# A change to a kernel

A Trainium2 kernel in Tile. Each change is traced through the code before it is run; then its result is given, and at the end why.

## The inputs

From the reference program:

~~~python
D_MODEL = 1024
BATCH = 1
SEQ = 512
DEPTH = 1
MIX_WIDTH = D_MODEL
NSA_WIDTH = MIX_WIDTH // 2
NSA_HEAD_DIM = 64
NSA_HEADS = NSA_WIDTH // NSA_HEAD_DIM
NSA_KV_HEADS = 2
NSA_GROUP = NSA_HEADS // NSA_KV_HEADS
NSA_KV_WIDTH = NSA_KV_HEADS * NSA_HEAD_DIM
CMP_STRIDE = 16
CMP_BLOCK = 2 * CMP_STRIDE
CMP_HIDDEN = 4 * NSA_HEAD_DIM
SEL_BLOCK = 64
N_SELECT = 16
WINDOW = 512
Q_BLOCK = 128
FORCED_SCORE = 1.0e4
MLSTM_WIDTH = MIX_WIDTH - NSA_WIDTH
MLSTM_HEADS = 4
MLSTM_V_DIM = MLSTM_WIDTH // MLSTM_HEADS
MLSTM_QK_DIM = MLSTM_V_DIM // 2
MLSTM_QK_WIDTH = MLSTM_HEADS * MLSTM_QK_DIM
MLSTM_CHUNK = 64
CONV_WIDTH = 4
REL_BUCKETS = 32
REL_MAX_DISTANCE = 128
MEM_TOKENS = 256
XATTN_HEADS = 4
XATTN_HEAD_DIM = D_MODEL // XATTN_HEADS
D_FF = -(-8 * D_MODEL // (3 * 256)) * 256
NORM_EPS = 1e-6
NEG_INF = -1.0e30
IN_WIDTH = sum(IN_SIZES)
IN_OFFSETS = tuple(int(o) for o in np.cumsum(IN_SIZES)[:-1])
DEPTH_2 = 2
N_A = DEPTH_2 // 2
N_B = DEPTH_2 - N_A
N_HEADS = 16
def setup_inputs(seed=0):
    out = dict(first_inputs(seed))
    for name, value in second_inputs(seed + 1).items():
        if name != "x":
            out[name + "_2"] = value
    return out
def setup_inputs(seed=0):
    import zlib
    import numpy as np
    out = dict(_drawn_inputs(seed))
    spreads = {}
    factors = {'cmp_pos_k': 8.0,
     'cmp_pos_v': 6.615,
     'conv_b': 5.522,
     'mlstm_norm': 3.57,
     'mix_norm_post': 3.404,
     'xattn_norm_pre': 4.263,
     'mem_norm': 2.747,
     'xattn_norm_post': 4.194,
     'ffn_norm_pre': 3.757,
     'ffn_norm_post': 5.925,
     'ffn1_norm_2': 8.0,
     'mix_norm_2': 8.0,
     'ffn2_norm_2': 8.0,
     'conv_b_pw1_2': 59.51,
     'conv_b_dw_2': 53.205,
     'conv_ln_g_2': 45.592,
     'conv_ln_b_2': 64.0,
     'conv_b_pw2_2': 61.584,
     'kv_norm_2': 26.468,
     'final_norm_2': 8.698}
    for name, (base, spread) in spreads.items():
        noise = np.random.default_rng([zlib.crc32(name.encode()), seed]).standard_normal(out[name].shape)
        drawn = base * np.exp(spread * noise) if base else spread * noise
        out[name] = __import__('jax').numpy.asarray(drawn.astype(out[name].dtype))
    for name, factor in factors.items():
        out[name] = (out[name] * factor).astype(out[name].dtype)
    return out
~~~

## The kernel

This version passes the check below. Parts that the changes do not touch are left out, as marked.

~~~python
import math
from contextlib import ExitStack
import numpy as np
import concourse.bass as bass
import concourse.tile as tile
from concourse import mybir
from concourse._compat import with_exitstack
F32 = mybir.dt.float32
F32R = mybir.dt.float32r
AF = mybir.ActivationFunctionType
ALU = mybir.AluOpType
P = 128
S = 512
D = 1024
KT = D // P
NT = S // P
DFF = 2816
FT = DFF // P
FH = FT // 2
MEM = 256
NEG = -1.0e30
FLOOR = 1.0e29
NSA_H = 8
BUCKETS = 32
CMP_N = 31
BW = 640
WB = (3, 4)
LAG = 3
XORDER = "Q0 Q1 Q2 P3 Q3 P4 S0 P5 S1 V0 Q4 Q5 P6 S2 V1 Q6 P7 Q7 S3 V2 V3"
WHOLE = slice(0, S)
HALVES = (slice(0, S // 2), slice(S // 2, S))
VECS = [
    ("mix_norm_pre", 8), ("mix_norm_post", 8), ("xattn_norm_pre", 8), ("mem_norm", 8),
    ("xattn_norm_post", 8), ("ffn_norm_pre", 8), ("ffn_norm_post", 8),
    ("ffn1_norm_0", 8), ("ffn1_norm_1", 8), ("mix_norm_0", 8), ("mix_norm_1", 8),
# ... lines 36 to 44 left out
VW = _o
@with_exitstack
def kernel_body(ctx: ExitStack, tc: tile.TileContext, t: dict, out: bass.AP, stop=None):
    nc = tc.nc
    const = ctx.enter_context(tc.tile_pool(name="const", bufs=1))
    act_p = ctx.enter_context(tc.tile_pool(name="act_p", bufs=1))
    wp = ctx.enter_context(tc.tile_pool(name="wp", bufs=3))
    dramp = ctx.enter_context(tc.tile_pool(name="dramp", bufs=1, space=bass.MemoryType.DRAM))
    uid = [0]
    def nm(s):
        uid[0] += 1
        return f"{s}_{uid[0]}"
    psum = ctx.enter_context(tc.tile_pool(name="psum", bufs=1, space=bass.MemoryType.PSUM))
    banks = {"mm": 2, "sc": 3, "tr": 2, "po": 1}
    turn = {"mm": ["mm", "tr", "mm", "tr", "po"], "at": ["sc"]}
    def ps_tile(tag):
        return psum.tile([P, 512], F32, tag=tag, bufs=banks[tag], name=nm(tag))
    def next_tile(kind):
        turn[kind].append(turn[kind].pop(0))
        return ps_tile(turn[kind][-1])
    def mm_tile():
        return next_tile("mm")
    def at_tile():
        return next_tile("at")
    def f32(ap):
        return ap.bitcast(F32)
    nhalf = const.tile([P, 4], F32, name="nhalf")
    nc.gpsimd.memset(nhalf, -0.5)
    nc.scalar.activation(const.tile([P, 4], F32, name="warm0"), nhalf, AF.Copy)
    vec = const.tile([P, VW], F32, name="vec")
    nc.scalar.dma_start(vec, t["vecs"])
    def load_x():
        xa = act_p.tile([P, KT, S], F32, name=nm("x"), tag="x")
        return xa, [xa[:, j] for j in range(KT)]
# ... lines 79 to 81 left out
    for j in range(KT):
        nc.sync.dma_start(x[j], t["xT"][j * P : (j + 1) * P, :])
        if j == KT - 2:
            w_next.append(wp.tile([P, D], F32, tag="wraw", bufs=WB[0], name="w_next"))
            nc.sync.dma_start(w_next[0], t["w_in_f"][1])
        if j == 0:
            w_first = wp.tile([P, D], F32, tag="wraw", bufs=WB[0], name="w_first")
# ... lines 89 to 91 left out
    ident = const.tile([P, P], F32, name="ident")
    nc.sync.dma_start(ident, t["ident"])
    tri = const.tile([P, P], F32, name="tri")
    nc.sync.dma_start(tri, t["tri"])
    t_strict = const.tile([P, P], F32, name="t_strict")
    nc.sync.dma_start(t_strict, t["tri_strict"])
    ones = const.tile([P, P], F32, name="ones")
    nc.vector.memset(ones, 1.0)
    def v(name, j):
        o = VOFF[name] + j
        return vec[:, o : o + 1]
# ... lines 103 to 116 left out
    def load_w(ap, width, raw=None, pieces=1, hp=1):
        if raw is None:
            raw = wp.tile([P, width], F32, tag="wraw", bufs=WB[0], name=nm("wraw"))
            nc.sync.dma_start(raw, ap)
        hi = wp.tile([P, width], F32R, tag="whi", bufs=WB[1], name=nm("whi"))
        lo = wp.tile([P, width], F32R, tag="wlo", bufs=WB[1], name=nm("wlo"))
        split(raw, hi, lo, pieces=pieces, hp=hp)
        return hi, lo
    def mm3(ps, lh, ll, rh, rl, start, stop):
        nc.tensor.matmul(ps, lh, rh, start=start, stop=False)
        nc.tensor.matmul(ps, lh, rl, start=False, stop=False)
        nc.tensor.matmul(ps, ll, rh, start=False, stop=stop)
    chain = []
    pe_order = ExitStack()
    def tick():
        if chain:
            chain[0][0] -= 1
            if chain[0][0] == 0:
                chain.pop(0)[1]()
    def order_pe():
        pe_order.enter_context(tc.manual_schedule(engines={mybir.EngineType.PE}))
    def free_pe():
        while chain:
            chain.pop(0)[1]()
        pe_order.close()
    def proj(ps, w, xs, ts=WHOLE):
        projs([(ps, w)], xs, ts)
    def projs(sets, xs, ts):
        for k in range(KT):
            sl = slice(k * P, (k + 1) * P)
            for ps, (hi, lo) in sets:
                mm3(ps[:, ts], hi[:, sl], lo[:, sl], xs[k][0][:, ts], xs[k][1][:, ts], k == 0, k == KT - 1)
                tick()
    def square_acc(src, j, state, ts=WHOLE, apart=False, eng=nc.gpsimd):
        if j == KT - 1 and apart:
            if "last" not in state:
                state["last"] = act_p.tile([P, S], F32, tag="sqlast", name=nm("sqlast"))
            nc.scalar.activation(state["last"][:, ts], src[:, ts], AF.Square)
            return
        sq = act_p.tile([P, S], F32, tag="sq", bufs=2, name=nm("sq"))
# ... lines 157 to 159 left out
        elif j == 1:
            state["acc"] = act_p.tile([P, S], F32, tag="sqacc", name=nm("sqacc"))
# ... lines 162 to 164 left out
    def inv_rms(state, eps=1e-6, ts=WHOLE, psum_only=False):
        if not state:
            for j in range(KT):
                square_acc(x[j], j, state, eng=nc.vector)
        sums = rms_sums(state, eps, ts)
        rt, pb = rms_rows(sums, ts)
        if psum_only:
            return rt, pb
        rb = act_p.tile([P, S], F32, tag="rb", bufs=2, name=nm("rb"))[:, : ts.stop - ts.start]
        nc.vector.tensor_copy(rb, pb)
        return rt, rb
    def rms_sums(state, eps, ts):
# ... lines 177 to 183 left out
        ms = act_p.tile([P, 4], F32, tag="ms", bufs=2, name=nm("ms"))
# ... lines 185 to 187 left out
        rt = act_p.tile([P, 4], F32, tag="rt", bufs=3, name=nm("rt"))
        nc.gpsimd.tensor_tensor(rt[:, :n], ms[:, :n], nhalf[:, :n], ALU.pow)
        return rt
    def rms_rows(rt, ts):
        n = (ts.stop - ts.start) // P
        pb = at_tile()
        for i in range(n):
            nc.tensor.transpose(pb[:, i * P : (i + 1) * P], rt[:, i : i + 1].to_broadcast([P, P]), ident)
        return rt, pb[:, : n * P]
    def split_x(j, gname):
        h = act_p.tile([P, S], F32R, tag=f"xh{j}", name=nm(f"xh{j}"))
        lo = act_p.tile([P, S], F32R, tag=f"xl{j}", name=nm(f"xl{j}"))
        split(x[j], h, lo, v(gname, j))
        return h, lo
    def post_norm_add(y, state, nxt):
        st2, xs = {}, []
        for j in range(KT):
            xs.append([act_p.tile([P, S], F32R, tag=f"x{q}{j}", name=nm(f"x{q}{j}")) for q in "hl"])
        def step(ts):
            sums = []
            def finish():
                _, rb = rms_rows(sums[0], ts)
                with tc.manual_schedule(engines={mybir.EngineType.DVE}):
                    for i in range(KT + LAG):
                        if i < KT:
                            nc.vector.tensor_tensor(y[i][:, ts], y[i][:, ts], rb, ALU.mult)
                            nc.gpsimd.tensor_tensor(x[i][:, ts], x[i][:, ts], y[i][:, ts], ALU.add)
                        if i >= LAG:
                            j = i - LAG
                            split(x[j][:, ts], xs[j][0][:, ts], xs[j][1][:, ts], v(nxt, j))
            chain.append([5, lambda: sums.append(rms_sums(state, 1e-6, ts))])
            chain.append([5, finish])
        return xs, st2, step
    def ffn(fp, xs, st, wg, wu, wd, out_cb, head=0, tail=0, step=None):
        r = []
        def up(p, pg, pu):
# ... lines 224 to 226 left out
            gr = fp.tile([P, S], F32, tag="gr", bufs=2, name=nm("gr"))
            nc.vector.tensor_tensor(gr, pg, rb, ALU.mult)
            nc.scalar.activation(gr, gr, AF.Silu)
            su = fp.tile([P, S], F32, tag="su", bufs=2, name=nm("su"))
            nc.vector.tensor_tensor(su, pu, rb, ALU.mult)
            nc.vector.tensor_tensor(su, su, gr, ALU.mult)
            hh = fp.tile([P, S], F32R, tag=f"hh{p}", name=nm("hh"))
            hl = fp.tile([P, S], F32R, tag=f"hl{p}", name=nm("hl"))
            split(su, hh, hl)
            return hh, hl
        def down(half, n, ws, pd, h, ts=WHOLE):
            for k in range(FH):
                hi, lo = ws[k // 6]
                sl = slice(k % 6 * P, (k % 6 + 1) * P)
                mm3(pd[:, ts], hi[:, sl], lo[:, sl], h[k][0][:, ts], h[k][1][:, ts], k == 0, k == FH - 1)
                tick()
        for half in range(2):
# ... lines 244 to 246 left out
            pss = [(mm_tile(), mm_tile()) for n in range(nh)]
            for ts in HALVES:
                for n in range(nh):
                    projs(list(zip(pss[n], ws[n])), xs, ts)
# ... lines 251 to 263 left out
            def load_down(n):
                return [load_w(wd[half, n][:, a * P : b * P], (b - a) * P) for a, b in ((0, 6), (6, FH))]
# ... lines 266 to 272 left out
            if nt:
                order_pe()
            for ts in HALVES:
                for n in ws:
                    down(half, n, ws[n], pds[n], h, ts)
                    out_cb(half, n, pds[n], ts)
                if nt and step:
                    step(ts)
    def linear_out(xs, w, cb, tail=0, step=None):
        for n in range(KT - tail):
            wt = load_w(w[n], D)
            ps = mm_tile() if n % 2 else at_tile()
            proj(ps, wt, xs)
            cb(n, ps, WHOLE)
        ws = {n: load_w(w[n], D) for n in range(KT - tail, KT)}
        pss = {n: mm_tile() if n % 2 else at_tile() for n in ws}
        if tail:
            order_pe()
        for ts in HALVES:
            for n in ws:
                proj(pss[n], ws[n], xs, ts)
                cb(n, pss[n], ts)
            if step:
                step(ts)
    def dump():
        for j in range(KT):
            nc.sync.dma_start(out[j * P : (j + 1) * P, :], x[j])
    def open_pool(name, side, **kw):
        st_ = ExitStack()
        return st_, st_.enter_context(tc.tile_pool(name=name, bufs=1, side=side, **kw))
# ... lines 303 to 312 left out
    def feat(i):
        w = raw0.pop() if raw0 else load_w(t["w_in_f"][i], D, w_next.pop() if w_next else None, 2, 2)
        ps = mm_tile()
        proj(ps, w, xs)
        return ps
# ... lines 318 to 324 left out
    relb = bq.tile([BUCKETS + 1, NSA_H], F32, name="relb")
    nc.vector.memset(relb[BUCKETS : BUCKETS + 1, :], NEG)
    nc.sync.dma_start(relb[0:BUCKETS, :], t["rel_bias_T"])
    onehot = bq.tile([P, 1024], F32, tag="Xh", name="onehot")[0 : BUCKETS + 1, 0:BW]
    nc.sync.dma_start(onehot, t["onehot"])
    flip = bq.tile([P, 2, 64], F32, tag="hidT", name="flip").rearrange("p a b -> p (a b)")
    nc.sync.dma_start(flip, t["flip"])
    urow = bq.tile([P, 1024], F32, tag="Xl", name="urow")[0:NSA_H, 0:BW]
# ... lines 333 to 337 left out
    uscr = dramp.tile([NSA_H, BW], F32, name="uscr")
# ... lines 339 to 349 left out
    rb = act_p.tile([P, S], F32, tag="rb", bufs=2, name=nm("rb"))
    nc.vector.tensor_copy(rb, got[1])
    for ps, nme in zip(first, ("kc", "vc")):
        X = cq.tile([P, 2, 544], F32, name=f"X{nme}")
# ... lines 354 to 360 left out
    gsum = mp.tile([P, S], F32, name="gsum")
    nc.vector.tensor_tensor(gsum, ps, rb, ALU.mult)
    gsig = cq.tile([32, S], F32, name="gsig")
    nc.scalar.activation(gsig, gsum[0:32], AF.Sigmoid)
    _, T = load_x()
    def bias_tile(h):
        b = uscr[h : h + 1, 0:1]
        tf = mp.tile([P, 516], F32, tag=f"smo{h % 4}", name=nm("tf"))[:, :S]
        nc.scalar.dma_start(tf, bass.AP(tensor=b.tensor, offset=b.offset, ap=[[1, P], [1, S]]))
        pf = at_tile()
        nc.tensor.matmul(pf, flip, tf, start=True, stop=True)
        nc.scalar.activation(T[h], pf, AF.Copy, scale=-1.0)
    kz = {}
    for bi, br in enumerate(("slc", "win")):
        ps = feat(3 + bi) if bi else raw4
        for kv in range(2):
            z = na.tile([P, S], F32, name=f"kz_{br}{kv}")
# ... lines 378 to 382 left out
    kcz = na.tile([P, P], F32, name="kcz")
    nc.gpsimd.memset(kcz, 0.0)
    vbd = na.tile([P, P], F32, name="vbd")
    nc.gpsimd.memset(vbd, 0.0)
    w2 = cq.tile([P, 2, 2, P], F32, name="w2")
    nc.sync.dma_start(w2, t["cmp_w2"])
    def cmp_hidden(which, nme):
        X = cmpx[nme]
        Xp = cq.tile([P, 16, 2, 32], F32, tag="Xp", name=nm("Xp"))
# ... lines 392 to 397 left out
        Xh = cq.tile([P, 16, 64], F32R, tag="Xh", name=nm("Xh"))
        Xl = cq.tile([P, 16, 64], F32R, tag="Xl", name=nm("Xl"))
# ... lines 400 to 409 left out
    def cmp_out(which, ph):
        hid = cq.tile([64, 256], F32, tag="hid", name=nm("hid"))
# ... lines 412 to 415 left out
        hidT = cq.tile([P, 2, 64], F32, tag="hidT", name=nm("hidT"))
# ... lines 417 to 431 left out
    for p in range(4):
        ps = feat(5 + p)
        q = na.tile([P, S], F32, name=f"qn{p}")
# ... lines 435 to 440 left out
    ig = act_p.tile([P, S], F32, tag="sq", bufs=2, name="ig")[0:4]
    fg = act_p.tile([P, S], F32, tag="sq", bufs=2, name="fg")[0:4]
# ... lines 443 to 445 left out
    ab = act_p.tile([P, S], F32, tag="sqacc", name="ab")[0:4]
# ... lines 447 to 450 left out
    Fc = act_p.tile([P, S], F32, tag="rb", bufs=2, name="Fc")[0:4]
    nc.vector.tensor_tensor_scan(Fc, ones[0:4, 0:1].to_broadcast([4, S]), fg, 0.0, ALU.mult, ALU.add)
    nc.vector.tensor_tensor(ig, ig, Fc, ALU.subtract)
    nM = act_p.tile([P, S], F32, tag="sqlast", name="nM")
# ... lines 455 to 462 left out
    Gt = mp.tile([P, NT, 4], F32, name="Gt")
    emt = mp.tile([P, NT, 4], F32, name="emt")
# ... lines 465 to 467 left out
    gtok = na.tile([P, NT, 24], F32, name="gtok")
# ... lines 469 to 472 left out
    def token_tiles(chunks, wd, xs_, ntok, cb, ws=None):
        per = 1024 // wd
        ws = ws or [load_w(c, 1024) for c in chunks]
        for i in range(ntok):
            ps = mm_tile()
            ts_ = slice(i * P, (i + 1) * P)
            for k in range(KT):
                hi, lo = ws[k // per]
                sl = slice((k % per) * wd, (k % per + 1) * wd)
                mm3(ps[:, :wd], xs_[k][0][:, ts_], xs_[k][1][:, ts_], hi[:, sl], lo[:, sl], k == 0, k == KT - 1)
                tick()
            cb(i, ps[:, :wd])
    vnsa = na.tile([P, NT, 256], F32, name="vnsa")
# ... lines 486 to 489 left out
    nw_s, nw = open_pool("nw", "right")
    ymix = []
    turn["mm"] = ["mm"]
    Pc = [nw.tile([P, P], F32, name=f"Pc{i}") for i in range(NT)]
    for i in range(NT):
        nc.gpsimd.memset(Pc[i], 0.0)
    def coef(sums, h, br, floor):
        sc = nw.tile([P, NT], F32, tag="coef", bufs=4, name=nm("coef"))
        if floor:
            nc.vector.tensor_scalar(sums, sums, 1e-30, None, ALU.max)
        nc.vector.reciprocal(sc, sums)
        nc.vector.tensor_tensor(sc, sc, gtok[:, :, 3 * h + br], ALU.mult)
        return sc
    def softmax_rows(ps, bias, ptile, sm, masked):
        nmx = nw.tile([P, 1], F32, tag="nmx", bufs=8, name=nm("nmx"))
        nc.vector.tensor_tensor_reduce(masked, ps, bias, 1.0, FLOOR, ALU.add, ALU.min, nmx)
        nc.scalar.activation(ptile, masked, AF.Exp, bias=nmx, scale=-1.0, accum_out=sm)
    def nsa_cmp(p):
        heads = (p, 4 + p)
        cs_ = [nw.tile([P, NT], F32, tag=f"cs{hx}", bufs=2, name=nm("cs")) for hx in range(2)]
        for i in range(NT):
# ... lines 511 to 513 left out
            for hx, h in enumerate(heads):
                c0 = 415 - 128 * i
                msk = nw.tile([P, 32], F32, tag="cmsk", bufs=4, name=nm("cmsk"))
                softmax_rows(sc[:, 32 * hx : 32 * hx + n_i], T[h][:, c0 : c0 + 16 * (n_i - 1) + 1 : 16],
                             Pc[i][:, 32 * hx : 32 * hx + n_i], cs_[hx][:, i : i + 1], msk[:, :n_i])
        for hx, h in enumerate(heads):
            cf = coef(cs_[hx], h, 0, True)
            for i in range(NT):
                seg = Pc[i][:, 32 * hx : 32 * hx + 32]
                nc.gpsimd.tensor_scalar(seg, seg, cf[:, i : i + 1], 1.0, ALU.mult, ALU.mult)
    def nsa_cmp_out(p):
        po = ps_tile("po")
        ptc = ps_tile("tr")
        for i in range(NT):
            nc.tensor.transpose(ptc[:, i * P : (i + 1) * P], Pc[i], ident)
        PcT = nw.tile([P, S], F32, tag="PcT", name=nm("PcT"))
        nc.vector.tensor_copy(PcT, ptc)
        nc.tensor.matmul(po, vbd, PcT, start=True, stop=False)
        return po
    def nsa_scores(p, bi, hx):
        br, h = ("slc", "win")[bi], p + 4 * hx
        sums = nw.tile([P, NT], F32, tag="sums", bufs=4, name=nm("sums"))
        Ps = []
        for i in range(NT):
            L = (i + 1) * P
            sc = ps_tile("sc")
            nc.tensor.matmul(sc[:, :L], qn[p][:, i * P : (i + 1) * P], kz[br, hx][:, :L], start=True, stop=True)
            pt_ = nw.tile([P, L], F32, tag=f"P{i}", bufs=3, name=nm("P"))
            softmax_rows(sc[:, :L], T[h][:, S - L :], pt_, sums[:, i : i + 1], pt_)
            Ps.append(pt_)
        cf = coef(sums, h, 1 + bi, False)
        for i in range(NT):
            nc.gpsimd.tensor_scalar(Ps[i], Ps[i], cf[:, i : i + 1], 1.0, ALU.mult, ALU.mult)
        return Ps
    def nsa_transpose(hx, Ps):
        pt = nw.tile([P, 1280], F32, tag=f"PT{hx}", name=nm("PT"))
        o = 0
        for js in ((0,), (1,), (2, 3)):
            tr = ps_tile("tr")
            c = 0
            for j in js:
                for i in range(j, NT):
                    nc.tensor.transpose(tr[:, c : c + P], Ps[i][:, j * P : (j + 1) * P], ident)
                    c += P
            if js[0] == 0:
                nc.vector.tensor_copy(pt[:, o : o + c], tr[:, :c])
            else:
                nc.scalar.activation(pt[:, o : o + c], tr[:, :c], AF.Copy)
            o += c
        return pt
    def nsa_values(po, bi, PT):
        o = 0
        for j in range(NT):
            n = S - j * P
            for hx in range(2):
                c0 = bi * 128 + hx * 64
                nc.tensor.matmul(po[64 * hx : 64 * hx + 64, j * P :], vnsa[:, j, c0 : c0 + 64],
                                 PT[hx][:, o : o + n], start=False, stop=bi == 1 and j == NT - 1)
            o += n
    units = [(p, bi, hx) for p in range(4) for bi in range(2) for hx in range(2)]
    live, PT, po = {}, {}, None
    nsa_cmp(0)
    for u in range(len(units) + 1):
        if u < len(units):
            live[u] = nsa_scores(*units[u])
        if u:
            p, bi, hx = units[u - 1]
            if bi == 0 and hx == 0:
                po = nsa_cmp_out(p)
            PT[hx] = nsa_transpose(hx, live.pop(u - 1))
            if hx == 1:
                nsa_values(po, bi, PT)
                if bi == 1:
                    yh = yn.tile([P, S], F32R, name=f"ynh{p}")
                    yl = yn.tile([P, S], F32R, name=f"ynl{p}")
                    split(po, yh, yl)
                    ymix.append((yh, yl))
            elif bi == 1 and p < 3:
                nsa_cmp(p + 1)
    qkm = []
    for c in range(4):
        ps = feat(9 + c)
        u = mp.tile([P, 516], F32, tag="smo3", name=nm("cu"))[:, : 3 + S]
        nc.gpsimd.memset(u[:, 0:3], 0.0)
        nc.vector.tensor_tensor(u[:, 3:], ps, rb, ALU.mult)
        a = mp.tile([P, 516], F32, tag=f"smo{c % 2}", name=nm("ca"))[:, :S]
        cw = VOFF["conv_w"] + 4 * c
        nc.vector.tensor_scalar(a, u[:, 0:S], vec[:, cw : cw + 1], None, ALU.mult)
        for k in range(1, 4):
            nc.vector.scalar_tensor_tensor(a, u[:, k : k + S], vec[:, cw + k : cw + k + 1], a, ALU.mult, ALU.add)
        if c < 2:
            zs = []
            for hf in range(2):
                z = mp.tile([P, S], F32, name=f"qm{c}{hf}")
                nc.gpsimd.memset(z[64 - 64 * hf : 128 - 64 * hf], 0.0)
                r = slice(64 * hf, 64 * hf + 64)
                nc.scalar.activation(z[r], a[r], AF.Silu, bias=v("conv_b", c)[r])
                zs.append(z)
            qkm.append(zs)
        else:
            z = mp.tile([P, S], F32, name=f"km{c}")
            nc.scalar.activation(z, a, AF.Silu, bias=v("conv_b", c))
            qkm.append(z)
    vml = mp.tile([P, NT, 4, 130], F32, name="vml")
    nc.gpsimd.memset(vml[:, :, :, 128:130], 1.0)
    for g in range(2):
        token_tiles([t["w_in_mv"][g, c] for c in range(2)], 256, xs, NT,
                    lambda i, ps, g=g: nc.scalar.activation(
                        vml[:, i, 2 * g : 2 * g + 2, 0:128], ps.rearrange("p (h d) -> p h d", h=2), AF.Copy,
                        scale=rt[:, i : i + 1]))
    smo = []
    for h in range(4):
        ps = feat(13 + h)
        z = mp.tile([P, 516], F32, tag=f"smo{h}", name=nm("smo"))[:, :S]
        nc.vector.tensor_tensor(z, ps, rb, ALU.mult)
        smo.append(z)
    nw_s.close()
    na_s.close()
    kv_s, kvm = open_pool("kvm", "right")
    kmem = [kvm.tile([P, MEM], F32, name=f"kmem{n}") for n in range(KT)]
    vmem = [kvm.tile([P, D], F32, name=f"vmem{i}") for i in range(2)]
    mm_s, mq = open_pool("mq", "right")
    mst, ms_ = {}, []
    for c in range(2):
        mraw = wp.tile([P, 4, MEM], F32, tag="wraw", bufs=WB[0], name=nm("memT"))
        nc.sync.dma_start(mraw, t["memT"][c].rearrange("p (k s) -> p k s", k=4))
        for k in range(4):
            j = 4 * c + k
            if j % 2 == 0:
                h2 = act_p.tile([P, 2, MEM], F32R, tag=f"xh{j // 2}", name=nm("memh"))
                l2 = act_p.tile([P, 2, MEM], F32R, tag=f"xl{j // 2}", name=nm("meml"))
            h, lo = h2[:, j % 2], l2[:, j % 2]
            split(mraw[:, k], h, lo, v("mem_norm", j))
            square_acc(mraw[:, k], j, mst, slice(0, MEM))
            ms_.append((h, lo))
    mrt, mrb = inv_rms(mst, ts=slice(0, MEM))
    lp_s, lp = open_pool("lp", "left")
    selh = lp.tile([P, 4, P], F32, name="selh")
    nc.gpsimd.memset(selh, 0.0)
    nc.scalar.dma_start(selh[0:4], t["selh"])
    for hp in range(2):
        As = {}
        for h in (2 * hp, 2 * hp + 1):
            pb = ps_tile("tr")
            nc.tensor.matmul(pb, selh[:, h], nM, start=True, stop=True)
            Mb = lp.tile([P, NT, P], F32, tag="Mb", name=nm("Mb"))
            pbv = pb.rearrange("p (i c) -> p i c", i=4)
            nc.vector.tensor_tensor(Mb, pbv, tri.unsqueeze(1).to_broadcast([P, NT, P]), ALU.add)
            for j in range(NT):
                n = S - j * P
                sc = ps_tile("sc")
                nc.tensor.matmul(sc[:, :n], qkm[2 + hp][:, j * P : (j + 1) * P], qkm[hp][h % 2][:, j * P :],
                                 start=True, stop=True)
                W = lp.tile([P, n], F32, tag=f"Wm{h % 2}{j}", name=nm("Wm"))
                nc.scalar.activation(W[:, 0:P], Mb[:, j], AF.Exp, bias=Gt[:, j, h : h + 1])
                if n > P:
                    nc.scalar.activation(W[:, P:], pb[:, (j + 1) * P :], AF.Exp, bias=Gt[:, j, h : h + 1])
                nc.vector.scalar_tensor_tensor(W, sc[:, :n], 0.125, W, ALU.mult, ALU.mult)
                As[h, j] = W
        yt = lp.tile([P, NT, 2, P], F32, tag="yt", name=nm("yt"))
        for i in range(NT):
            pn = ps_tile("sc").rearrange("p (h d) -> p h d", h=2)
            for hx in range(2):
                h = 2 * hp + hx
                for j in range(i + 1):
                    nc.tensor.matmul(pn[:, hx, 0:130], As[h, j][:, (i - j) * P : (i - j + 1) * P], vml[:, j, h],
                                     start=j == 0, stop=j == i)
            dn = lp.tile([P, 2], F32, tag="dn", bufs=4, name=nm("dn"))
            sq_ = lp.tile([P, 2], F32, tag="sqs", bufs=4, name=nm("sqs"))
            nsq = lp.tile([P, P], F32, tag="nsq", bufs=2, name=nm("nsq"))
            nc.scalar.activation(dn, pn[:, :, 128], AF.Abs)
            for hx in range(2):
                nc.scalar.activation(nsq, pn[:, hx, 0:P], AF.Square, accum_out=sq_[:, hx : hx + 1])
            nc.vector.tensor_tensor(dn, dn, emt[:, i, 2 * hp : 2 * hp + 2], ALU.max)
            nc.vector.scalar_tensor_tensor(dn, dn, 1e-6, dn, ALU.mult, ALU.mult)
            nc.vector.scalar_tensor_tensor(dn, sq_, 1.0 / 128, dn, ALU.mult, ALU.add)
            nc.gpsimd.tensor_tensor(dn, dn, nhalf[:, 0:2], ALU.pow)
            for hx in range(2):
                nc.vector.tensor_scalar(yt[:, i, hx], pn[:, hx, 0:P], dn[:, hx : hx + 1], None, ALU.mult)
        for hx in range(2):
            h = 2 * hp + hx
            nc.scalar.activation(smo[h], smo[h], AF.Sigmoid)
            tr = ps_tile("tr")
            for i in range(NT):
                nc.tensor.transpose(tr[:, i * P : (i + 1) * P], yt[:, i, hx], ident)
            nc.vector.tensor_tensor(smo[h], smo[h], tr, ALU.mult)
            yh = act_p.tile([P, S], F32R, tag=f"xh{4 + h}", name=nm("yh"))
            yl = act_p.tile([P, S], F32R, tag=f"xl{4 + h}", name=nm("yl"))
            split(smo[h], yh, yl, v("mlstm_norm", h))
            ymix.append((yh, yl))
    lp_s.close()
    ml_s.close()
    def mem_keys(n):
        w = load_w(t["w_xk"][n], D)
        ps = mm_tile()
        proj(ps, w, ms_, slice(0, MEM))
        nc.vector.tensor_tensor(kmem[n], ps[:, :MEM], mrb, ALU.mult)
    def mem_values(g, ws=None):
        token_tiles([t["w_xv"][g, c] for c in range(2)], 256, ms_, 2,
                    lambda i, ps: nc.scalar.activation(vmem[i][:, g * 256 : (g + 1) * 256], ps, AF.Copy,
                                                       scale=mrt[:, i : i + 1]), ws)
    for n in range(KT):
        mem_keys(n)
    for g in range(4):
        mem_values(g)
    xa, x = load_x()
    for j in range(KT):
        nc.sync.dma_start(x[j], t["xT"][j * P : (j + 1) * P, :])
    yp_s, yp = open_pool("yp", "left")
    y = [yp.tile([P, S], F32, name=f"y{j}") for j in range(KT)]
    yst = {}
    def y_cb(gname):
        def cb(n, ps, ts):
            square_acc(ps, n, yst, ts, True)
            nc.scalar.activation(y[n][:, ts], ps[:, ts], AF.Copy, scale=v(gname, n))
        return cb
    xs, st, norm = None, None, None
    def mix_step(ts):
        nonlocal xs, st, norm
        if norm is None:
            xs, st, norm = post_norm_add(y, yst, "xattn_norm_pre")
        norm(ts)
    linear_out(ymix, t["w_out"], y_cb("mix_norm_post"), 3, mix_step)
    yp_s.close()
    yn_s.close()
    mm_s.close()
    turn.update(mm=["mm", "tr"], at=["sc", "sc", "sc", "po"])
    if stop == "mix":
        dump()
        kv_s.close()
        return
    xp_s, xp = open_pool("xp", "left")
    qp_s, qp = open_pool("qp", "right")
    oh = []
    def x_proj(n):
        if n < head:
            ps = pss[n]
        else:
            wt = load_w(t["w_xq"][n], D)
            ps = mm_tile() if n % 2 else at_tile()
            proj(ps, wt, xs)
        return ps
    def x_query(n, ps):
        d = n % 2
        qf = qp.tile([P, S], F32, tag="qf", bufs=2, name=nm("qf"))
        nc.vector.scalar_tensor_tensor(qf, ps, 1.0 / 16.0, rb, ALU.mult, ALU.mult)
        h = qp.tile([P, S], F32R, tag=f"qxh{d}", bufs=2, name=nm("qxh"))
        lo = qp.tile([P, S], F32R, tag=f"qxl{d}", bufs=2, name=nm("qxl"))
        split(qf, h, lo)
        qx[n] = (h, lo)
    def x_scores(hd):
        km2, prs = [], []
        for d in range(2):
            h = qp.tile([P, MEM], F32R, tag=f"kh{d}", bufs=2, name=nm("kh"))
            lo = qp.tile([P, MEM], F32R, tag=f"kl{d}", bufs=2, name=nm("kl"))
            split(kmem[2 * hd + d], h, lo)
            km2.append((h, lo))
        for i in range(NT):
            sc = mm_tile()
            for d in range(2):
                q_, k_ = qx[2 * hd + d], km2[d]
                sl = slice(i * P, (i + 1) * P)
                mm3(sc[:, :MEM], q_[0][:, sl], q_[1][:, sl], k_[0], k_[1], d == 0, d == 1)
            st_ = qp.tile([P, 4], F32, tag="xst", bufs=8, name=nm("xst"))
            nc.vector.tensor_reduce(st_[:, 0:1], sc[:, :MEM], mybir.AxisListType.X, ALU.max, negate=True)
            pr = qp.tile([P, MEM], F32, tag="xpr", bufs=8, name=nm("xpr"))
            nc.scalar.activation(pr, sc[:, :MEM], AF.Exp, bias=st_[:, 0:1], accum_out=st_[:, 1:2])
            nc.vector.reciprocal(st_[:, 2:3], st_[:, 1:2])
            nc.gpsimd.tensor_scalar(pr, pr, st_[:, 2:3], 1.0, ALU.mult, ALU.mult)
            prs.append(pr)
        return prs
    def x_values(hd, prs):
        vs_ = []
        for m in range(2):
            h = qp.tile([P, 256], F32R, tag=f"vh{m}", name=nm("vh"))
            lo = qp.tile([P, 256], F32R, tag=f"vl{m}", name=nm("vl"))
            split(vmem[m][:, hd * 256 : hd * 256 + 256], h, lo)
            vs_.append((h, lo))
        pT = []
        for m in range(2):
            tr = at_tile()
            for i in range(NT):
                nc.tensor.transpose(tr[:, i * P : (i + 1) * P], prs[i][:, m * P : (m + 1) * P], ident)
            h = qp.tile([P, S], F32R, tag=f"pTh{m}", name=nm("pTh"))
            lo = qp.tile([P, S], F32R, tag=f"pTl{m}", name=nm("pTl"))
            split(tr, h, lo)
            pT.append((h, lo))
        for d in range(2):
            f = 2 * hd + d
            ps = mm_tile()
            for m in range(2):
                vh, vl = vs_[m]
                mm3(ps, vh[:, d * P : d * P + P], vl[:, d * P : d * P + P], pT[m][0], pT[m][1], m == 0, m == 1)
            h = xp.tile([P, S], F32R, name=f"oh{f}")
            lo = xp.tile([P, S], F32R, name=f"ol{f}")
            split(ps, h, lo)
            oh.append((h, lo))
    qx = {}
    head = 3
    ws = [load_w(t["w_xq"][n], D, pieces=4) for n in range(head)]
    pss = [mm_tile() for n in range(head)]
    for ts in HALVES:
        projs(list(zip(pss, ws)), xs, ts)
    free_pe()
    _, rb = inv_rms(st)
    prs = {}
    for step in XORDER.split():
        k, n = step[0], int(step[1:])
        if k == "P":
            pss[n:] = [x_proj(n)]
        elif k == "Q":
            x_query(n, pss[n])
        elif k == "S":
            prs[n] = x_scores(n)
        else:
            x_values(n, prs[n])
    qp_s.close()
    yp_s, yp = open_pool("yp2", "right")
    y = [yp.tile([P, S], F32, name=f"yx{j}") for j in range(KT)]
    yst = {}
    xs, st, step = post_norm_add(y, yst, "ffn_norm_pre")
    linear_out(oh, t["w_xo"], y_cb("xattn_norm_post"), 3, step)
    xp_s.close()
    yp_s.close()
    kv_s.close()
    if stop == "xattn":
        dump()
        return
    fs = ExitStack()
    fp = fs.enter_context(tc.tile_pool(name="fp", bufs=1))
    y = [fp.tile([P, S], F32, name=f"yf{j}") for j in range(KT)]
    yst = {}
    def ff_cb(half, n, ps, ts):
        if half == 0:
            nc.scalar.activation(y[n], ps, AF.Copy)
        else:
            nc.vector.tensor_tensor(y[n][:, ts], y[n][:, ts], ps[:, ts], ALU.add)
            square_acc(y[n], n, yst, ts, True)
            nc.scalar.activation(y[n][:, ts], y[n][:, ts], AF.Copy, scale=v("ffn_norm_post", n))
    xs2, st2, step = post_norm_add(y, yst, "ffn1_norm_0")
    ffn(fp, xs, st, t["wg0"], t["wu0"], t["wd0"], ff_cb, 2, 2, step)
    xs, st = xs2, st2
    fs.close()
    if stop == "ffn":
        dump()
        return
    last_add = [None]
    def half_ffn(xs, st, idx, nxt, head=0, tail=0, step=None, ap=False):
        st2, xs2 = {}, []
        def cb(half, n, ps, ts):
            last_add[0] = nc.vector.scalar_tensor_tensor(x[n][:, ts], ps[:, ts], 0.5, x[n][:, ts], ALU.mult, ALU.add)
            if half == 1:
                if nxt is not None:
                    xs2.append(split_x(n, nxt))
                square_acc(x[n], n, st2, ts, ap)
        with tc.tile_pool(name=f"fp{idx}", bufs=1) as fp:
            ffn(fp, xs, st, t[f"wg{idx}"], t[f"wu{idx}"], t[f"wd{idx}"], cb, head, tail,
                step and (lambda ts: step(st2, ts)))
        return xs2, st2
    xs, st = half_ffn(xs, st, 1, "mix_norm_0", head=2)
    if stop == "f1":
        dump()
        return
    rt, rb = inv_rms(st)
    cs = ExitStack()
    cp = cs.enter_context(tc.tile_pool(name="cp", bufs=1))
    conv = []
    macc = cp.tile([P, S], F32, name="macc")
    lst = {}
    dmask = cp.tile([P, 32], F32, name="dmask")
    nc.scalar.dma_start(dmask, t["dmask"])
    wtap = cp.tile([P, KT * 32], F32, name="wtap")
    nc.scalar.dma_start(wtap, t["w_tap"])
    G = 5
    def gate(j, pg, pa, gl, ts):
        gt = cp.tile([P, S], F32, tag="gt", bufs=2, name=nm("gt"))[:, ts]
        nc.vector.tensor_tensor(gt, pg[:, ts], rb[:, ts], ALU.mult)
        nc.scalar.activation(gt, gt, AF.Sigmoid, bias=v("b_pw1", KT + j))
        g = gl[:, 30 + ts.start : 30 + ts.stop]
        nc.vector.tensor_tensor(g, pa[:, ts], rb[:, ts], ALU.mult)
        nc.vector.scalar_tensor_tensor(g, g, v("b_pw1", j), gt, ALU.add, ALU.mult)
    def replicate(gl, R, ts):
        c0 = ts.start + 4 * G - 4 if ts.start else 0
        w = ts.stop + 4 * G - 4 - c0
        scr = dramp.tile([P, S + 4 * G], F32, tag="glscr", bufs=2, name=nm("glscr"))
        nc.sync.dma_start(scr[:, : w + 4], gl[:, c0 : c0 + w + 4])
        for r in range(4):
            a = scr[0:1, r : r + 1]
            nc.sync.dma_start(R[32 * r : 32 * r + 32, :, c0 : c0 + w],
                              bass.AP(tensor=a.tensor, offset=a.offset, ap=[[S + 4 * G, 32], [32 * (S + 4 * G), 4], [1, w]]))
    def glu_tiles(j):
        sets = [(at_tile(), load_w(t["w_pw1"][KT + j], D)), (mm_tile(), load_w(t["w_pw1"][j], D))]
        gl = cp.tile([P, 544], F32, tag="gl", bufs=3, name=nm("gl"))
        nc.gpsimd.memset(gl[:, 0:30], 0.0)
        R = cp.tile([P, 4, S + 4 * G - 4], F32, tag="R", bufs=2, name=nm("R"))
        wbd = cp.tile([P, 4 * G, 32], F32, tag="wbd", bufs=2, name=nm("wbd"))
        nc.gpsimd.tensor_tensor(wbd, dmask.unsqueeze(1).to_broadcast([P, 4 * G, 32]),
                                wtap[:, 32 * j : 32 * j + 4 * G].unsqueeze(2).to_broadcast([P, 4 * G, 32]), ALU.mult)
        conv.append(cp.tile([P, S], F32, name=f"conv{j}"))
        return sets, gl, R, wbd
    def glu(j, sets, gl, R, wbd, ts=WHOLE):
        if ts == WHOLE:
            for ps, w in sets:
                proj(ps, w, xs)
        else:
            projs(sets, xs, ts)
        gate(j, sets[0][0], sets[1][0], gl, ts)
        replicate(gl, R, ts)
    def depthwise(j, sets, gl, R, wbd, ts=WHOLE):
        pc = at_tile()
        for g in range(G):
            for cg in range(4):
                nc.tensor.matmul(pc[32 * cg : 32 * cg + 32, ts], wbd[:, 4 * g + cg],
                                 R[:, cg, 4 * g + ts.start : 4 * g + ts.stop],
                                 start=g == 0, stop=g == G - 1, tile_position=(0, 32 * cg))
        c = conv[j][:, ts]
        c2 = cp.tile([P, S], F32, tag="c2", bufs=2, name=nm("c2"))[:, ts]
        tap = lambda k: gl[:, k + ts.start : k + ts.stop]
        k0 = 4 * G
        nc.vector.tensor_scalar(c2, tap(k0), v("w_dw", 31 * j + k0), v("b_dw", j), ALU.mult, ALU.add)
        nc.vector.tensor_scalar(c, tap(k0 + 1), v("w_dw", 31 * j + k0 + 1), None, ALU.mult)
        for k in range(k0 + 2, 31):
            d = c2 if (k - k0) % 2 == 0 else c
# ... lines 937 to 944 left out
    def ln_sums(ts):
# ... lines 946 to 953 left out
        lm = cp.tile([P, 8], F32, tag="lm", bufs=2, name=nm("lm"))[:, : 2 * n]
        nc.vector.tensor_scalar(lm, pr[:, 0 : 2 * n], 1.0 / D, None, ALU.mult)
        nc.vector.scalar_tensor_tensor(lm, pr[:, 2 * n : 4 * n], 1.0 / D, lm, ALU.mult, ALU.add)
        m2 = cp.tile([P, 4], F32, tag="m2", bufs=2, name=nm("m2"))[:, :n]
# ... lines 958 to 960 left out
    def ln_mean(n, lm, m2, ts):
# ... lines 962 to 964 left out
        mu = cp.tile([P, S], F32, tag="mu", name=nm("mu"))[:, : n * P]
# ... lines 966 to 974 left out
    def ln_finish(n, lm, m2, ts):
        pb = at_tile()
        for i in range(n):
            nc.tensor.transpose(pb[:, i * P : (i + 1) * P], m2[:, i : i + 1].to_broadcast([P, P]), ident)
        for j in range(KT):
            c = conv[j][:, ts]
            last = nc.vector.tensor_tensor(c, c, pb[:, : n * P], ALU.mult)
            nc.scalar.activation(c, c, AF.Silu, bias=v("ln_b", j), scale=v("ln_g", j))
            split(c, ys[j][0][:, ts], ys[j][1][:, ts])
        return last
# ... lines 985 to 993 left out
    tl = glu_tiles(j)
    glu(j, *tl, ts=HALVES[0])
    depthwise(j - 1, *pend)
    ws = [load_w(t["w_pw2"][n], D, pieces=2) for n in range(2)]
    glu(j, *tl, ts=HALVES[1])
    nc.scalar.activation(cp.tile([P, 1], F32, name="warm"), ident[:, 0:1], AF.Silu)
    depthwise(j, *tl, ts=HALVES[0])
    ys = [[act_p.tile([P, S], F32R, tag=f"x{q}{j}", name=nm(f"c{q}{j}")) for q in "hl"] for j in range(KT)]
    sums = ln_sums(HALVES[0])
    ln_mean(*sums, HALVES[0])
    last = ln_finish(*sums, HALVES[0])
    depthwise(j, *tl, ts=HALVES[1])
    st2, xs2 = {}, []
    def pw2_cb(n, ps, ts):
        nc.vector.scalar_tensor_tensor(x[n], ps, v("b_pw2", n), x[n], ALU.add, ALU.add)
        xs2.append(split_x(n, "ffn2_norm_0"))
        square_acc(x[n], n, st2)
# ... lines 1011 to 1013 left out
    sums = []
    chain.append([8, lambda: sums.extend(ln_sums(HALVES[1]))])
    chain.append([5, lambda: ln_mean(*sums, HALVES[1])])
    chain.append([6, lambda: ln_finish(*sums, HALVES[1])])
    sets = list(zip(pss, ws))
    for ts in HALVES:
        projs(sets[:2], ys, ts)
        projs(sets[2:], ys, ts)
# ... lines 1022 to 1039 left out
    kp = kvs.enter_context(tc.tile_pool(name="kp", bufs=1))
    rt, rb = inv_rms(st)
    ksh = []
    for n in range(KT):
# ... lines 1044 to 1046 left out
        k_ = kp.tile([P, S], F32, tag=f"ksh{n}", name=f"ksh{n}")
        nc.vector.tensor_tensor(k_, ps, rb, ALU.mult)
        ksh.append(k_)
    vsh = kp.tile([P, NT, D], F32, name="vsh")
# ... lines 1051 to 1062 left out
    sp = ss.enter_context(tc.tile_pool(name="sp", bufs=1))
    at_out = []
    def stick_proj(ps, w, half):
        hi, lo = w
        for k in range(4 * half, 4 * half + 4):
            sl = slice(k * P, (k + 1) * P)
            mm3(ps, hi[:, sl], lo[:, sl], xs[k][0], xs[k][1], k == 0, k == KT - 1)
    def stick_scores(n, hx, ps):
        qz = sp.tile([P, S], F32, tag=f"qz{hx}", bufs=2, name=nm("qz"))
# ... lines 1072 to 1075 left out
        for i in range(NT):
            L = (i + 1) * P
            sc = mm_tile()
            nc.tensor.matmul(sc[:, :L], qz[:, i * P : (i + 1) * P], ksh[n][:, :L], start=True, stop=True)
            be = sp.tile([P, L], F32, tag=f"be{i}", bufs=2, name=nm("be"))
            ob = sp.tile([P, S + 1], F32, tag="ob", bufs=3, name=nm("ob"))
            rm = sp.tile([P, S], F32, tag="rm", bufs=3, name=nm("rm"))
            dg = sp.tile([P, P], F32, tag="dg", bufs=3, name=nm("dg"))
# ... lines 1084 to 1096 left out
    def stick_transpose(hx, Ws):
        pt = sp.tile([P, 1280], F32, tag=f"PT{hx}", bufs=1, name=nm("PT"))
# ... lines 1099 to 1112 left out
    def stick_values(n, PTs):
# ... lines 1114 to 1122 left out
        h = kp.tile([P, S], F32R, tag=f"ksh{n}", name=f"sh{n}")
        lo = sp.tile([P, S], F32R, name=f"sl{n}")
# ... lines 1125 to 1148 left out
    def wo_cb(n, ps, ts):
        nc.vector.tensor_tensor(x[n], x[n], ps, ALU.add)
        xs2.append(split_x(n, "ffn2_norm_1"))
        square_acc(x[n], n, st2)
    linear_out(at_out, t["w_o"], wo_cb)
    ss.close()
    kvs.close()
# ... lines 1156 to 1159 left out
    def final(st, ts):
        if ts == HALVES[0]:
            sums = []
            chain.append([5, lambda: sums.append(rms_sums(st, 1e-6, ts))])
            chain.append([5, lambda: rows.append(rms_rows(sums[0], ts)[1])])
            return
        rows.append(inv_rms(st, ts=ts, psum_only=True)[1])
        with tc.issue_after(last_add[0].ins):
            for ts, rb in zip(HALVES, rows):
                rs = act_p.tile([P, S], F32, tag="rb", bufs=2, name=nm("rs"))
# ... lines 1170 to 1181 left out
def _tile_cols(w):
    K, N = w.shape
    return np.ascontiguousarray(w.reshape(K // P, P, N // P, P).transpose(2, 1, 0, 3)).reshape(N // P, P, K)
def _tile_rows(w, per):
    K, N = w.shape
    return np.ascontiguousarray(w.reshape(K // (P * per), per, P, N).transpose(0, 2, 1, 3)).reshape(-1, P, per * N)
def _quarters(w):
    return np.stack([_tile_rows(w[:, g : g + 256], 4) for g in range(0, w.shape[1], 256)])
def _tile_down(w):
    a = w.reshape(2, FH, P, KT, P).transpose(0, 3, 2, 1, 4)
    return np.ascontiguousarray(a).reshape(2, KT, P, FH * P)
def _bucket(d):
    n = np.maximum(d, 0)
    nf = np.maximum(n, 1).astype(np.float32)
    big = 16 + (np.log(nf / np.float32(16)) / np.float32(math.log(8.0)) * np.float32(16)).astype(np.int32)
    return np.where(n < 16, n, np.minimum(big, BUCKETS - 1))
def _layout(i):
# ... lines 1199 to 1230 left out
    d["w_in_mv"] = _quarters(mv)
    wo = i["w_out"][0]
    d["w_out"] = _tile_cols(np.concatenate([wo[:512][pair], wo[512:]], axis=0))
    d["cmp_w1"] = np.stack([_tile_rows(i["cmp_w1_k"][0], 4), _tile_rows(i["cmp_w1_v"][0], 4)])
    w2 = np.stack([np.concatenate([i[n][0], i[n][0]], axis=1) for n in ("cmp_w2_k", "cmp_w2_v")])
# ... lines 1236 to 1254 left out
    def col(a):
        return a.reshape(-1, P).T
    gbias = np.zeros((P, 2), f)
    gbias[32:36, 0], gbias[64:68, 1] = i["mlstm_gate_bias"][0][0], i["mlstm_gate_bias"][0][1]
    vs = {
        "mix_norm_pre": col(i["mix_norm_pre"][0]), "mix_norm_post": col(i["mix_norm_post"][0]),
        "xattn_norm_pre": col(i["xattn_norm_pre"][0]), "mem_norm": col(i["mem_norm"][0]),
        "xattn_norm_post": col(i["xattn_norm_post"][0]), "ffn_norm_pre": col(i["ffn_norm_pre"][0]),
# ... lines 1263 to 1277 left out
def kernel(**inputs):
    import concourse.bacc as _bacc
    from concourse.bass_utils import run_bass_kernel_spmd as _run
    arrays = _layout({k: np.asarray(a) for k, a in inputs.items()})
    nc = _bacc.Bacc("TRN2", target_bir_lowering=False, num_devices=1)
    t = {k: nc.dram_tensor(k, a.shape, mybir.dt.from_np(a.dtype), kind="ExternalInput").ap() for k, a in arrays.items()}
    out = nc.dram_tensor("outT", (D, S), F32, kind="ExternalOutput").ap()
    with tile.TileContext(nc, schedule_with_timeline_sim=True) as tc:
        kernel_body(tc, t, out)
    r = _run(nc, [arrays], core_ids=[0])
    return np.ascontiguousarray(np.asarray(r.results[0]["outT"]).T)[None]
~~~

## The check

Each version is built for the chip and then run in the instruction-level simulator with its race detector on. The run must end, and the outputs must be finite and agree with the reference within bounds. A version can fail by a data race, a semaphore race, a deadlock, NaN or inf, wrong values, a read of memory that it has not written, or a refusal by the build. The simulator fills memory that was never written with NaN and refuses most reads of bytes that still belong to an earlier tile. Tile gives a tile its slot at its first write; tiles of one tag take their slots in the order in which the code first writes them, while other ready work may be reordered; a deadlock over slots is found when the kernel is built.

## Change 1, to the kernel above

~~~diff
--- before.py
+++ after.py
@@ -714,7 +714,7 @@
                                                        scale=mrt[:, i : i + 1]), ws)
     for n in range(KT):
         mem_keys(n)
-    for g in range(4):
+    for g in range(3):
         mem_values(g)
     xa, x = load_x()
     for j in range(KT):
@@ -733,6 +733,8 @@
         if norm is None:
             xs, st, norm = post_norm_add(y, yst, "xattn_norm_pre")
         norm(ts)
+        if ts == HALVES[0]:
+            mem_values(3)
     linear_out(ymix, t["w_out"], y_cb("mix_norm_post"), 3, mix_step)
     yp_s.close()
     yn_s.close()
~~~

### Trace

1. Hunk one: the loop over `mem_values` shrinks to `range(3)`, so vmem columns 768:1024 are not written there. Hunk two: `mix_step`, when `ts == HALVES[0]`, calls `mem_values(3)` after `norm(ts)`. It touches tags wraw (3 slots), whi and wlo (`WB[1]` = 4 slots each), PSUM tag mm (2 banks), `ms_` (tags xh0..3, xl0..3), `mrt`, vmem, and the `chain` countdown through `tick()`.

2. Coverage of vmem. Groups 0, 1, 2 write columns 0:768 and group 3 writes 768:1024 in both vmem tiles. First reader is `x_values(3, ...)`, after `linear_out`. The kvm pool closes much later, and the `mm_s.close()` also follows `linear_out`. The values are all written before they are read, so this closes.

3. Where the call falls in `linear_out(ymix, t["w_out"], ..., 3, mix_step)`. With tail = 3, n = 0..4 run whole. Then `ws = {n: load_w(w[n], D) ...}` for n = 5, 6, 7, and `pss = {n: mm_tile() if n % 2 else at_tile() ...}`. Then `order_pe()` enters `manual_schedule(engines={PE})`, which is closed only by the later `free_pe()`. Under it PE instructions keep code order: half 0 of n = 5, 6, 7; the body of `mix_step`; half 1 of n = 5, 6, 7.

4. Which PSUM banks are held? Before the NSA units, `turn["mm"] = ["mm"]` was set, and `turn.update(mm=["mm", "tr"], ...)` runs only after this `linear_out`. So each `mm_tile()` here is tag mm, `banks["mm"]` = 2. pss[5] and pss[7] are mm tiles, pss[6] is sc. Half 0 writes columns 0:256 of each, so both mm banks are taken at that point. Neither can be released: half 1 does `proj(pss[n], ws[n], xs, ts)` and `cb` reads `ps[:, ts]` for columns 256:512.

5. What does the new call need? `token_tiles` with ntok = 2 runs `ps = mm_tile()` for i = 0. That is a third mm tile while two are live. Its first write is the k = 0 matmul, which needs the slot of pss[5]. That slot is free after the half 1 `square_acc` and `activation` of n = 5, which need the half 1 matmuls of n = 5. Those matmuls stand behind the token_tiles matmul in the fixed PE order. The circle is: new matmul waits for the release of pss[5]; the release waits for the half 1 matmuls; these wait for the new matmul to be issued.

6. Could the scheduler move the half 1 matmuls forward? Only if PE were free to reorder; `order_pe()` rules that out and nothing between calls `free_pe()`. The earlier mm tiles of n = 1, 3 are already released and give the two slots that pss[5] and pss[7] hold, so no spare slot exists.

7. Weight slots, separately. whi and wlo have 4 slots each; w5, w6, w7 hold three until half 1. `ws = ws or [load_w(c, 1024) for c in chunks]` with g = 3 loads two more. The first takes the slot of w4. The second needs the slot of w5, last read by half 1 of n = 5. With `per` = 1024 // 256 = 4, k = 4..7 read `ws[1]`, so the matmuls of i = 0, k = 4 wait for a split that waits for PE instructions behind them. This is a second cycle of the same sort. wraw with 3 slots does not bind, since raw tiles are released after their split.

8. Does the chain add a fault? `norm(ts)` appends [5, sums] and [5, finish]. token_tiles ticks 8 times per i, so the sums fire at tick 5 (i = 0, k = 4) and finish at tick 10 (i = 1, k = 1). `finish` splits into new tiles tagged xh0.., while `ms_` still holds xh0..3 and is read through i = 1, k = 7. Those splits wait for the remaining new matmuls; the transposes of `rms_rows` use an sc bank and do not read the splits. The body of split is left out, so its engines are not judged; no extra cycle is needed for the verdict.

9. `mrt` has tag rt with 3 slots. The new rt tile at tick 5 leaves mrt its own slot, so its reads in `cb` stay good.

10. Weighing. Two slot cycles are certain on every schedule, because PE order is fixed: the mm bank cycle is met first, at i = 0, k = 0, then the whi/wlo cycle at k = 4. Both are deadlocks over slots, found while the kernel is built. No value, race or uninitialised read can come before that. The forecast is a deadlock.

Verdict before the run: it deadlocks (chance of passing: 3 in 100).

### Result

The version deadlocked.

~~~text
DeadlockException: Deadlock detected!
Tile kh_943_4559 (needed by I-4561, InstActivation from kernel.py::109) is waiting for a slot of tag 'kh0' of pool 'qp' (bufs=2); all of that tag's slots are held by kh_885_4317, kh_905_4408.
Tile kh_945_4563 (needed by I-4565, InstActivation from kernel.py::109) is waiting for a slot of tag 'kh1' of pool 'qp' (bufs=2); all of that tag's slots are held by kh_887_4321, kh_907_4412.
Tile vh_959_4619 (needed by I-4621, InstActivation from kernel.py::109) is waiting for a slot of tag 'vh0' of pool 'qp' (bufs=1); all of that tag's slots are held by vh_921_4468.
Tile vh_961_4623 (needed by I-4625, InstActivation from kernel.py::109) is waiting for a slot of tag 'vh1' of pool 'qp' (bufs=1); all of that tag's slots are held by vh_923_4472.
Tile whi_825_3773 (needed by I-3775, InstActivation from kernel.py::109) is waiting for a slot of tag 'whi' of pool 'wp' (bufs=4); all of that tag's slots are held by whi_791_3645, whi_794_3651, whi_797_3657, whi_822_3767.
Tile wraw_841_3986 (needed by I-3987, InstDMACopy from kernel.py::120) is waiting for a slot of tag 'wraw' of pool 'wp' (bufs=3); all of that tag's slots are held by wraw_824_3771, wraw_835_3968, wraw_838_3977.
Tile mm_827_3777 (needed by I-3778, InstMatmult from kernel.py::126) is waiting for a slot of tag 'mm' of pool 'psum' (bufs=2); all of that tag's slots are held by mm_799_3661, mm_801_3663.
If the tiles on a line above must be live at the same time, raise bufs= for their tag or give some of them another tag.
  line 1287, in kernel: with tile.TileContext(nc, schedule_with_timeline_sim=True) as tc:
~~~

## Trying a fix

Steps 5 and 7 found both circles: mm_827 waits on mm_799 and mm_801 (pss[5], pss[7]); whi_825, the second chunk, waits on whi_791, whi_794, whi_797 (w5 to w7) and whi_822. A tail of 2 leaves one mm bank and two weight slots.

~~~diff
--- before.py
+++ after.py
@@ -736,5 +736,5 @@
         if ts == HALVES[0]:
             mem_values(3)
-    linear_out(ymix, t["w_out"], y_cb("mix_norm_post"), 3, mix_step)
+    linear_out(ymix, t["w_out"], y_cb("mix_norm_post"), 2, mix_step)
     yp_s.close()
     yn_s.close()
~~~

Now n = 5 runs whole before the fixed order. The halves hold w6 and w7, so both chunks fit in 4 slots; pss[7] holds one mm bank, and the two value tiles take turns in the other. The splits into xh0 to xh3 wait only for value matmuls, which need nothing from them. No space is added. The unprinted split and rms_sums lines leave some risk of another circle. Chance of passing: 88 in 100.

The patched version passed the check.

The run confirms that both cycles are gone; the patched version was not run on a chip. The patch cures the fault for the check and keeps `mem_values(3)` between the halves. It gives up the split of n = 5 into halves. At tail 3, giving the value tiles a bank of `tr` or `sc` might end the bank circle but not the weight circle; it was not tried. "wait only for value matmuls" is false: those splits also read `x[j]` after its add.

## Why change 1 failed

Work put between two halves in a fixed PE order may not make a PE instruction ahead of the second half wait, directly or through a split, for a slot that is released only by the second half. The rule follows from `order_pe()`, which holds until `free_pe()`, and from the counts in `banks` and `WB`. Before the change, group 3 was computed ahead of `order_pe()`, and nothing between the halves asked for an mm bank or a weight slot. The kh and vh lines of the message are likely downstream of the stopped PE queue.

On a chip. The build stops while the instructions are being ordered, so no program exists and nothing reaches a chip.

The trace in hindsight. The forecast was right. Steps 4 to 6 decided it, and the message names the two holders of the mm banks.

Step 7 is right on `whi`: 3 + 1 slots held, the fifth waiting. Its reason for wraw, "since raw tiles are released after their split", falls short: the split of `wraw_824_3771` cannot finish without `whi_825_3773`, and the message shows wraw full with 824, 835 and 838 while `wraw_841_3986` waits. That backlog follows from the weight cycle and is not a third cause.

Step 8's ticks recount correctly. It left the body of `split` unjudged, and nothing in the verdict rests on it. Its account of what the splits wait for is incomplete: the slots of xh4 to xh7 belong to the last four entries of `ymix`, which the second half still reads. Those splits therefore wait for the second half, which is harmless where no PE instruction ahead of it waits for them. The patched version still runs `mem_values(3)` between the halves and passes, so the tick order and the late release of xh0 to xh3 add no deadlock at tail 2.

To carry over. When work is inserted between two halves that share open PSUM tiles under a fixed PE order, count the slots held across the halves, for PSUM and for each weight tag, against what the inserted work first writes. A raw tile counts as held for as long as its split waits for an output slot.
